# A change to a kernel

A Trainium2 kernel in raw Bass. Each change is traced through the code before it is run; then its result is given, and at the end why.

## The inputs

From the reference program:

~~~python
D_MODEL = 2048
BATCH = 1
SEQ = 256
DEPTH = 2
CHUNK = 64
QBLOCK = 128
N_A_LAYERS = DEPTH // 2
N_B_LAYERS = DEPTH - N_A_LAYERS
EXPAND = 2
W_A = EXPAND * D_MODEL
POOL_WINDOWS = (2, 4, 8, 16)
N_POOL_GROUPS = len(POOL_WINDOWS)
G_A = W_A // N_POOL_GROUPS
N_HEADS = 16
QK_NOPE = 128
QK_ROPE = 64
QK_HEAD = QK_NOPE + QK_ROPE
V_HEAD = 128
KV_LORA = 512
Q_LORA = 512
W_B = N_HEADS * V_HEAD
ROPE_THETA = 10000.0
EPS = 1e-6
DEPTH_2 = 1
HEAD_DIM = 64
A_HEADS = 16
A_KV_HEADS = 2
WINDOW = 128
BLOCK = 128
B_HEADS = 16
KV_RANK = 256
IDX_HEADS = 16
IDX_DIM = 64
TOPK_MAX = 256
NUM_BUCKETS = 32
MAX_DISTANCE = 128
D_FF = 5632
CONV_WIDTH = 3
NEG_INF = -1e30
IDX_SCALE = IDX_DIM ** -0.5 * IDX_HEADS ** -0.5
MIX_WIDTH = (A_HEADS + B_HEADS) * HEAD_DIM
A_Q = A_HEADS * HEAD_DIM
A_KV = A_KV_HEADS * HEAD_DIM
B_Q = B_HEADS * HEAD_DIM
I_Q = IDX_HEADS * IDX_DIM
IN_WIDTH = A_Q + 2 * A_KV + B_Q + KV_RANK + I_Q + IDX_DIM + IDX_HEADS
_drawn_inputs = setup_inputs
def setup_inputs(seed=0):
    out = dict(first_inputs(seed))
    for name, value in second_inputs(seed + 1).items():
        if name != "x":
            out[name + "_2"] = value
    return out
def setup_inputs(seed=0):
    import zlib
    import numpy as np
    out = dict(_drawn_inputs(seed))
    spreads = {}
    factors = {'a_norm_g': 3.294,
     'a_scale': 4.562,
     'kv_norm_g': 8.0,
     'kv_latent_g': 8.0,
     'k_norm_g': 8.0,
     'b_norm_g': 8.0,
     'b_q_latent_g': 8.0,
     'b_q_norm_g': 8.0,
     'norm_attn_2': 17.196,
     'attn_sinks_2': 64.0,
     'kv_norm_2': 64.0,
     'norm_ffn_2': 33.792,
     'conv_b_2': 62.104,
     'norm_final_2': 7.812,
     'b_mod_2': 3.54,
     'rel_bias_2': 8.0}
    for name, (base, spread) in spreads.items():
        noise = np.random.default_rng([zlib.crc32(name.encode()), seed]).standard_normal(out[name].shape)
        drawn = base * np.exp(spread * noise) if base else spread * noise
        out[name] = __import__('jax').numpy.asarray(drawn.astype(out[name].dtype))
    for name, factor in factors.items():
        out[name] = (out[name] * factor).astype(out[name].dtype)
    return out
~~~

## The kernel

This version passes the check below. Parts that the changes do not touch are left out, as marked.

~~~python
from contextlib import ExitStack, contextmanager
import numpy as np
import concourse.bass as bass
from concourse import mybir
F32 = mybir.dt.float32
F32R = mybir.dt.float32r
I32 = mybir.dt.int32
ALU = mybir.AluOpType
ACT = mybir.ActivationFunctionType
AX = mybir.AxisListType
P = 128
TOK = 256
HALVES = TOK // P
D = 2048
KD = D // P
# ... lines 16 to 22 left out
HEADS = 16
NOPE, ROPE, VD, LORA = 128, 64, 128, 512
QK = NOPE + ROPE
CHUNK = 64
PAIRS = HEADS // 2
HD = 64
TILES = HEADS * HD // P
# ... lines 30 to 33 left out
DFF = 5632
KF = DFF // P
FBLOCKS = DFF // 512
IDX_SCALE = HD ** -0.5 * HEADS ** -0.5
COL_QA, COL_KA, COL_VA, COL_QB, COL_C, COL_QI, COL_KW = 0, 1024, 1152, 1280, 2304, 2560, 3584
KW = HD + HEADS
T_KA, T_VA, T_QB, T_C, T_QI = COL_KA // P, COL_VA // P, COL_QB // P, COL_C // P, COL_QI // P
PROJ = COL_KW // P
N_VEC = 29
RING = 4
AHEAD = 3
SLAB_K = 2
SLAB_N = 512
SLAB = SLAB_K * SLAB_N
SC = P + TOK
V_A_NORM, V_A_SCALE, V_KV_NORM, V_KV_LAT, V_B_NORM, V_Q_LAT = 0, 16, 48, 64, 68, 84
V_NORM_ATTN, V_C, V_KV_NORM2, V_KN, V_QN, V_KR, V_QR, V_KRS, V_QRS = 88, 104, 120, 122, 123, 124, 125, 126, 127
V_BMOD, V_NORM_FFN, V_NORM_FIN, V_CONV, V_CONVB = 128, 224, 240, 256, 256 + 3 * KF
V_ROWS = V_CONVB + KF
# ... lines 53 to 57 left out
def constants():
# ... lines 59 to 72 left out
    parts["inv_freq"] = np.tile(np.float32(10000.0) ** (-np.arange(0, ROPE, 2, dtype=np.float32) / np.float32(ROPE)), 4)[:, None]
    parts["rope_sign"] = np.where(np.arange(P) % ROPE < ROPE // 2, -1.0, 1.0)[:, None]
    parts["head_rows"] = q // ROPE == np.arange(2)[None]
    n = TOK - 1 - np.arange(SC)
# ... lines 77 to 79 left out
    onehot = np.zeros((P, SC))
    onehot[bucket[n >= 0], np.arange(SC)[n >= 0]] = 1
# ... lines 82 to 87 left out
class Count:
    def __init__(self):
        self.base, self.k, self.i, self.per = 0, 0, None, 0
    def enter(self, i, per):
        self.i, self.per, self.base, self.k = i, per, self.base + self.k, 0
    def leave(self, n):
        assert self.k == self.per, (self.k, self.per)
# ... lines 95 to 100 left out
    def total(self):
        assert self.i is None
        return self.base + self.k
    def slot(self, ring):
        assert self.i is None or self.per % ring == 0
        return (self.base + self.k) % ring
    def turn(self, ring, add=0):
# ... lines 108 to 112 left out
        for c, per in counts:
# ... lines 114 to 117 left out
def two_block_kernel(nc, t, out, cols):
    fixed = ExitStack()
    with fixed:
# ... lines 121 to 125 left out
        h_hi = sb("h_hi", [P, KD, TOK], F32R)
        h_lo = sb("h_lo", [P, KD, TOK], F32R)
        raw = [sb(f"raw{s}", [P, SLAB]) for s in range(RING)]
        w_hi = [sb(f"w_hi{s}", [P, SLAB], F32R) for s in range(RING)]
        w_lo = [sb(f"w_lo{s}", [P, SLAB], F32R) for s in range(RING)]
        tmp = [sb(f"tmp{s}", [P, 4, TOK]) for s in range(2)]
        table = sb("table", [P, t["consts"].shape[1]])
# ... lines 133 to 142 left out
        rel = sb("rel", [BUCKETS, 2 * HEADS])
        lines = sb("lines", [2 * HEADS, SC])
        cos = sb("cos", [P, TOK])
        sin = sb("sin", [P, TOK])
        def tab(name, a=0, b=None, rows=P):
            lo, hi = cols[name]
            return table[0:rows, lo + a:(hi if b is None else lo + b)]
# ... lines 150 to 154 left out
        bias_lines = nc.dram_tensor("bias_lines", [2 * HEADS, P, SC], F32)
# ... lines 156 to 158 left out
        with ExitStack() as scope:
            x_tok = sb("x_tok", [P, HALVES, D], F32, scope)
            rows = [sb(f"vec_rows{s}", [P, P], F32, scope) for s in range(4)]
# ... lines 162 to 172 left out
        with ExitStack() as scope:
# ... lines 174 to 177 left out
            gate_b = sb("gate_b", [P, HEADS, TOK], F32, scope)
# ... lines 179 to 181 left out
            kr_sq = sb("kr_sq", [ROPE, TOK], F32, scope)
# ... lines 183 to 191 left out
            m_prob = sb("m_prob", [P, 2, SC], F32, scope)
            m_probT = sb("m_probT", [P, 2, SC], F32, scope)
# ... lines 194 to 201 left out
        with ExitStack() as scope:
            proj = sb("proj", [P, PROJ, TOK], F32, scope)
            bias = sb("bias", [P, HEADS, TOK], F32, scope)
# ... lines 205 to 208 left out
            wi_tok = sb("wi_tok", [P, HALVES, HEADS], F32, scope)
            lat_hi = sb("lat_hi", [P, 2, TOK], F32R, scope)
            lat_lo = sb("lat_lo", [P, 2, TOK], F32R, scope)
            kb = sb("kb", [P, TILES, TOK], F32, scope)
            vb_tok = sb("vb_tok", [P, HALVES, HEADS * HD], F32, scope)
            prob = [sb(f"prob{s}", [P, 2, SC], F32, scope) for s in range(AHEAD)]
            probT = [sb(f"probT{s}", [P, 2, SC], F32, scope) for s in range(2)]
            sinks = sb("sinks", [P, HEADS], F32, scope)
            idx, idx_work = probT[0][:, 0, :], probT[1][:, 0, :]
            sel = sb("sel", [P, SC], F32, scope)
# ... lines 219 to 233 left out
        raw_landed = [sem(f"raw_landed{s}") for s in range(RING)]
# ... lines 235 to 238 left out
        ident_in, table_in, vec_in, x_in, rel_in, pos_in, bias_in, bias_out, sinks_in = map(sem, (
            "ident_in", "table_in", "vec_in", "x_in", "rel_in", "pos_in", "bias_in", "bias_out", "sinks_in"))
        const_set, x_turned, vec_turned, vec_ready, line_sum, line_ready = map(sem, (
            "const_set", "x_turned", "vec_turned", "vec_ready", "line_sum", "line_ready"))
# ... lines 243 to 269 left out
        def query_parts(tile, split):
            w = tile[:, 0:SLAB_K * 2 * QK].rearrange("p (k n) -> p k n", k=SLAB_K)
            if split:
                return [w[:, :, a:b].rearrange("p k (e c) -> p k e c", e=2) for a, b in ((0, 2 * NOPE), (2 * NOPE, 2 * QK))]
            w = w.rearrange("p k (e c) -> p k e c", e=2)
            return [w[:, :, :, 0:NOPE], w[:, :, :, NOPE:QK]]
# ... lines 276 to 280 left out
        @block.sync
        def _(sp):
            slabs = Count()
            def load(src, k, n):
                sp.wait_ge(lo_ready, slabs.value(1))
                s = slabs.slot(RING)
                sp.dma_start(raw[s][:, 0:k * n].rearrange("p (k n) -> p k n", k=k),
                             src.rearrange("(k p) n -> p k n", p=P)).then_inc(raw_landed[s], 16)
                slabs.step()
            def stream(w, rows, row0, col0, n=SLAB_N):
                for r in range(0, rows, SLAB_K * P):
                    load(w[bass.ds(row0 + r, SLAB_K * P), bass.ds(col0, n)], SLAB_K, n)
            ident_cols = slice(*cols["ident"])
# ... lines 294 to 299 stand in the diff
                for half in range(2):
                    stream(a_in, D, 0, g * G_A + half * SLAB_N)
                for half in range(2):
                    stream(a_in, D, 0, g * G_A + (W_A + half * SLAB_N))
                for half in range(2):
                    stream(a_group, G_A, g * G_A, half * SLAB_N)
                for m in range(4):
                    stream(a_out, G_A, g * G_A, m * SLAB_N)
            stream(t["kv_w_a"], D, 0, 0)
            load(t["kv_w_a"][:, LORA:LORA + ROPE], KD, ROPE)
            stream(t["b_w_in"][0], D, 0, 0)
            with loop(sp, 2, [(slabs, 16)]) as i:
                for m in range(2):
# ... lines 313 to 316 left out
            with loop(sp, PAIRS // 2, [(slabs, 8)]) as i:
                pair(i * 2)
                pair(i * 2 + 1)
            for w in (t["b_w_out"][0],):
                with loop(sp, 2, [(slabs, 16)]) as i:
# ... lines 322 to 324 left out
            with loop(sp, 3, [(slabs, 16)]) as i:
# ... lines 326 to 330 left out
            for w in (t["w_uk_2"], t["w_uv_2"]):
                for r in range(RANK // P):
                    sp.wait_ge(lo_ready, slabs.value(1))
                    s = slabs.slot(RING)
                    sp.dma_start(raw[s][:, :].rearrange("p (h d) -> p h d", d=HD),
                                 w[0, :, r * P:(r + 1) * P, :].rearrange("h p d -> p h d")).then_inc(raw_landed[s], 16)
                    slabs.step()
            for r in range(2):
                with loop(sp, 2, [(slabs, 8)]) as i:
# ... lines 340 to 349 left out
            with loop(sp, FBLOCKS // 2, [(slabs, 48)]) as i:
# ... lines 351 to 355 left out
            for m in range(4):
                sp.wait_ge(y_copied, m + 1)
                sp.dma_start(out_v[:, :, m * 512:(m + 1) * 512], y_tok[m % 2][:, :, :]).then_inc(y_stored[m % 2], 16)
            for s in range(2):
                sp.wait_ge(y_stored[s], 32)
        @block.gpsimd
        def _(gp):
# ... lines 363 to 392 left out
            def bias_mask(kind, n):
                gp.wait_ge(bias_in, 16 * (n + 1))
                gp.tensor_tensor(bias[:, :, :], bias[:, :, :],
                                 tab(kind).unsqueeze(1).broadcast_to([P, HEADS, TOK]), ALU.add).then_inc(bias_ready, 1)
            def scale(kind):
                for p in range(TILES):
                    gp.wait_ge(att[kind]["inv"], p + 1)
                    pr, inv = prob[p % AHEAD], a_inv[p % AHEAD]
                    for half, (lo, hi) in enumerate(((0, P), (P, SC))):
                        for e in range(2):
                            last = gp.tensor_scalar(pr[:, e, lo:hi], pr[:, e, lo:hi], inv[:, half, e:e + 1], 1.0, ALU.mult, ALU.mult)
# ... lines 404 to 409 left out
        def _(act):
            slabs, done, macros, groups, lats = (Count() for _ in range(5))
            def split(n):
                for _ in range(n):
                    s = slabs.slot(RING)
                    act.wait_ge(raw_landed[s], slabs.turn(RING, 1) * 16)
                    act.wait_ge(slab_used, slabs.value(1))
                    act.activation(w_hi[s][:, :], raw[s][:, :], ACT.Copy).then_inc(hi_ready, 1)
                    slabs.step()
            def split_queries(n):
                for _ in range(n):
                    s = slabs.slot(RING)
                    act.wait_ge(raw_landed[s], slabs.turn(RING, 1) * 16)
# ... lines 423 to 425 left out
                    last.then_inc(hi_ready, 1)
                    slabs.step()
            def product(n):
                done.step(n)
                act.wait_ge(slab_used, done.value(RING))
                s = macros.slot(2)
                return s
            def taken(ins):
                ins.then_inc(acc_taken[macros.slot(2)], 1)
                macros.step()
            vec_src = [
                (0, V_A_NORM, 16, t["a_norm_g"][0]), (0, V_A_SCALE, 32, t["a_scale"][0]), (0, V_KV_NORM, 16, t["kv_norm_g"]),
                (0, V_KV_LAT, 4, t["kv_latent_g"]), (0, V_B_NORM, 16, t["b_norm_g"][0]), (0, V_Q_LAT, 4, t["b_q_latent_g"][0]),
# ... lines 439 to 467 stand in the diff
                act.activation(buffers[m % 2][:, :, :], xT[:, 4 * m:4 * m + 4, :], ACT.Square).then_inc(sq_ready, 1)
                groups.step()
            def tiles_final(m):
                by = macros.total() - 4 + m
                act.wait_ge(acc_taken[by % 2], by // 2 + 2)
            def root():
                act.wait_ge(sq_summed, groups.value())
                act.activation(rms_std[:, :], rms_sum, ACT.Sqrt, bias=eps[:, :], scale=1.0 / D).then_inc(std_ready, 1)
            def squares(first=False):
                for m in range(4):
                    if first:
                        act.wait_ge(x_ready, m + 1)
# ... lines 480 to 485 stand in the diff
                for j in range(KD // 2):
                    norms.step()
                    act.wait_ge(norm_ready, norms.value())
                    x = tmp[j // 2 % 2][:, j % 2 * 2:j % 2 * 2 + 2, :]
                    if shift is None:
                        last = act.activation(hi[:, 2 * j:2 * j + 2, :], x, ACT.Copy)
                    else:
                        for n in range(2):
                            c = 2 * j + n
                            last = act.activation(hi[:, c, :], x[:, n, :], ACT.Identity, bias=mod[:, shift, c:c + 1])
                    last.then_inc(h_hi_ready, 1)
            squares(first=True)
            act.wait_ge(vec_ready, 1)
# ... lines 499 to 501 left out
            with loop(act, GROUPS, [(slabs, 56), (done, 56), (macros, 10), (pools, 2)]) as g:
                def pooled_hi(q):
                    pools.step()
                    act.wait_ge(pool_ready, pools.value())
                    act.activation(pool_hi[:, 4 * q:4 * q + 4, :], tmp[q][:, :, :], ACT.Copy).then_inc(pool_hi_ready, 1)
                def y_split(q):
                    act.wait_ge(acc_taken[macros.slot(2)], macros.turn(2, 2))
                    macros.step()
                    act.activation(y_hi[:, 4 * q:4 * q + 4, :], tmp[q][:, :, :], ACT.Copy).then_inc(y_hi_ready, 1)
# ... lines 511 to 535 left out
            def latent_split(a, hi, k):
                act.wait_ge(lat_stat, lats.value())
                act.activation(rms_std[:, :], lat_sum, ACT.Sqrt, bias=eps[:, :], scale=1.0 / (k * P)).then_inc(lat_std, 1)
                act.wait_ge(lat_norm, lats.value())
                act.activation(hi[:, :, :], a[:, 0:k, :], ACT.Copy).then_inc(lat_hi_ready, 1)
            def swap_halves(o, x):
                for n in range(2):
                    to, x0 = n * ROPE, x[n]
# ... lines 544 to 558 left out
            after_taken()
            act.activation(kr_sq[:, :], kr_raw[0:ROPE, :], ACT.Square)
            act.activation(kr_raw[ROPE:P, :], kr_raw[0:ROPE, :], ACT.Copy)
            swap_halves(kr_swap, (kr_raw, kr_raw)).then_inc(kr_ready, 1)
            latent_split(kq[0], c_hi, 4)
            split(8)
            act.wait_ge(lat_lo_ready, 1)
            latent(kq[0], kq[1])
            latent_split(kq[0], q_hi, 4)
            for m in range(4):
                split(8 if m < 3 else 6)
                if m == 3:
                    split_queries(2)
# ... lines 572 to 584 stand in the diff
                macros.step()
                act.wait_ge(m_pv, pairs.value(1))
                act.activation(vs[slot][:, :, :], acc[s][:, 2:4, :], ACT.Copy)
                act.activation(tmp[0][:, 0:2, :], acc[s][:, 0:2, :], ACT.Square).then_inc(m_ksq, 1)
            def m_stage_q():
                s = product(2)
                macros.step()
                act.activation(tmp[0][:, 2:4, :], acc[s][:, 0:2, :], ACT.Square)
                act.activation(qr_sq[:, :], acc[s][:, 2, :], ACT.Square).then_inc(m_sq, 1)
                return s
            def m_swap(s):
                act.wait_ge(m_qk, pairs.value(1))
                swap_halves(qr_swap, (acc[s][0:ROPE, 2, :], acc[s][ROPE:P, 2, :])).then_inc(m_swapped, 1)
                pairs.step()
            def m_roots():
                act.wait_ge(m_stat, pairs.value())
                act.activation(m_root[:, :], sums[:, 1, 0:8], ACT.Sqrt, bias=eps[:, :], scale=1.0 / QK).then_inc(m_std, 1)
# ... lines 602 to 606 left out
            def m_turn_in():
                act.wait_ge(m_turned, heads.value())
                act.activation(m_probT[:, :, :], sums[:, :, 0:SC], ACT.Copy).then_inc(m_turned_in, 1)
            def m_spread_in():
                act.wait_ge(m_spread, pairs.value())
                act.activation(m_kinv[:, :], sums[:, 1, :], ACT.Copy, scale=QK ** -0.5).then_inc(m_kinv_ready, 1)
            outs = Count()
            def m_hi(p):
                outs.step()
                act.wait_ge(m_out_ready, outs.value())
                act.activation(h_hi[:, bass.ds(p * 2, 2), :], m_out[:, :, :], ACT.Copy).then_inc(m_mix_hi, 1)
            def m_exps():
                act.wait_ge(m_max_ready, heads.value(1))
                for half, (lo, hi) in enumerate(((0, P), (P, SC))):
                    for a in range(2):
                        last = act.activation(m_prob[:, a, lo:hi], m_prob[:, a, lo:hi], ACT.Exp, bias=m_neg[:, half, a:a + 1],
# ... lines 623 to 632 left out
            m_spread_in()
            q_set = m_stage_q()
            m_exps()
            m_swap(q_set)
            with loop(act, PAIRS // 2 - 1, [(slabs, 8), (done, 8), (macros, 4), (pairs, 2), (heads, 2), (outs, 2)]) as i:
                for a in range(2):
                    split_queries(2)
                    m_roots()
                    m_turn_in()
                    split(2)
                    m_stage_k(a)
                    m_spread_in()
                    m_hi(i * 2 + a)
# ... lines 646 to 651 stand in the diff
            m_hi(PAIRS - 2)
            m_spread_in()
            m_exps()
            split(2)
            m_turn_in()
            split(1)
            m_hi(PAIRS - 1)
            split(1)
            split(28)
            done.step(32)
            macros.step(4)
            def bias_load(n):
# ... lines 664 to 671 stand in the diff
                for m in range(2):
                    split(8)
                    s = product(8)
# ... lines 675 to 684 stand in the diff
            def attention(kind):
                sm = att[kind]
                for step in range(TILES + 3):
                    if 0 <= step - 2 < TILES:
                        p = step - 2
                        act.wait_ge(sm["turned"], p + 1)
                        if p >= 2:
                            act.wait_ge(sm["pv"], p - 1)
                        act.activation(probT[p % 2][:, :, :], side[:, :, 0:SC], ACT.Copy).then_inc(sm["turned_in"], 1)
                    if step - 3 >= 0:
                        p = step - 3
                        act.wait_ge(sm["pv"], p + 1)
                        act.activation(h_hi[:, p + kind * TILES, :], sums[:, p % 2, 0:TOK], ACT.Copy).then_inc(sm["mix_hi"], 1)
                    if step < TILES:
                        pr, a = prob[step % AHEAD], step % AHEAD
                        act.wait_ge(sm["max"], step + 1)
                        for half, (lo, hi) in enumerate(((0, P), (P, SC))):
                            for e in range(2):
                                last = act.activation(pr[:, e, lo:hi], pr[:, e, lo:hi], ACT.Exp,
                                                      bias=a_neg[a][:, half, e:e + 1], accum_out=a_sum[a][:, half, e:e + 1])
                        if kind == 0:
# ... lines 706 to 711 stand in the diff
                if p >= AHEAD:
                    act.wait_ge(idx_added, p - AHEAD + 1)
                act.activation(prob[p % AHEAD][:, :, :], acc_banks[p % 2][:, :, 0:SC], ACT.Relu).then_inc(idx_relu, 1)
            for o in ([kb[:, 4 * n:4 * n + 4, :] for n in range(2)], [vb_tok[:, n, :] for n in range(2)]):
                done.step(2)
                act.wait_ge(slab_used, done.value(RING))
                for n in range(2):
                    s = macros.slot(2)
                    x = acc[s][:, :, :] if len(o[n].shape) == 3 else flat(acc[s][:, :, :])
                    taken(act.activation(o[n], x, ACT.Copy))
                split(2)
            split(16)
# ... lines 724 to 752 left out
            split(8 - RING)
# ... lines 754 to 761 left out
        def _(dve):
            slabs, done, macros, norms, lats, steps = (Count() for _ in range(6))
            dve.sem_inc(lo_ready, RING)
# ... lines 765 to 772 left out
            def split(n):
                for _ in range(n):
                    s = slabs.slot(RING)
                    dve.wait_ge(hi_ready, slabs.value(1))
                    dve.tensor_tensor(w_lo[s][:, :], raw[s][:, :], f32(w_hi[s][:, :]), ALU.subtract).then_inc(lo_ready, 1)
                    slabs.step()
            def split_queries(n):
                for _ in range(n):
                    s = slabs.slot(RING)
# ... lines 782 to 786 left out
            def product(n):
                done.step(n)
                dve.wait_ge(slab_used, done.value(RING))
# ... lines 790 to 793 left out
            def col(c, n=1, rows=P):
                return vec[0:rows, c:c + n]
# ... lines 796 to 800 left out
            split(RING)
# ... lines 802 to 805 left out
            def norm(gain, shift=None, inv=True, hi=h_hi, lo=h_lo):
                first = h_lows.total()
                def part(j):
                    return tmp[j // 2 % 2][:, j % 2 * 2:j % 2 * 2 + 2, :]
                def scaled(j):
                    if j >= 4:
                        dve.wait_ge(h_lo_ready, first + j - 3)
# ... lines 813 to 819 left out
                def low(j):
# ... lines 821 to 823 left out
                    if shift is None:
                        last = dve.tensor_tensor(lo[:, c:c + 2, :], part(j), f32(hi[:, c:c + 2, :]), ALU.subtract)
                    else:
                        for n in range(2):
                            last = dve.scalar_tensor_tensor(lo[:, c + n, :], part(j)[:, n, :], mod[:, shift, c + n:c + n + 1],
# ... lines 829 to 857 left out
            dve.wait_ge(table_in, 16)
            pools, ys = Count(), Count()
            with loop(dve, GROUPS, [(slabs, 56), (done, 56), (macros, 10), (pools, 2), (ys, 2), (steps, 6), (mods, 1)]) as g:
                window = (g * g * g + g * 5) // 3 + 2
                def pool(q):
# ... lines 863 to 866 left out
                    link(dve.tensor_tensor(tmp[q][:, :, :], csum[:, :, PAD:PAD + TOK],
                                           csum[:, :, bass.ds(PAD - window, TOK)], ALU.subtract))
                    rc0 = cols["rcount"][0]
                    rcount = table[:, bass.ds(g * PAD + rc0, PAD)].unsqueeze(1).broadcast_to([P, 4, PAD])
                    link(dve.tensor_tensor(first16[:, :, :], tmp[q][:, :, 0:PAD], rcount, ALU.mult))
                    dve.tensor_tensor(first16[:, :, :], first16[:, :, :], acc[s][:, :, 0:PAD], ALU.subtract)
                    dve.scalar_tensor_tensor(tmp[q][:, :, :], tmp[q][:, :, :], table[:, bass.ds(g + cols["rwindow"][0], 1)],
# ... lines 874 to 876 left out
                    dve.tensor_copy(tmp[q][:, :, 0:PAD], first16[:, :, :]).then_inc(pool_ready, 1)
                def pooled_lo(q):
                    pools.step()
                    dve.wait_ge(pool_hi_ready, pools.value())
                    c = slice(4 * q, 4 * q + 4)
                    dve.tensor_tensor(pool_lo[:, c, :], tmp[q][:, :, :], f32(pool_hi[:, c, :]), ALU.subtract).then_inc(pool_lo_ready, 1)
                def gate(q):
                    s = product(4)
                    for n in range(4):
                        last = dve.scalar_tensor_tensor(tmp[q][:, n, :], acc[s][:, n, :], vec[:, bass.ds(g * 8 + (V_A_SCALE + 4 * q + n), 1)],
                                                        gate_a[:, 4 * q + n, :], ALU.mult, ALU.mult)
                    taken(last)
                def y_low(q):
                    ys.step()
                    dve.wait_ge(y_hi_ready, ys.value())
                    c = slice(4 * q, 4 * q + 4)
                    dve.tensor_tensor(y_lo[:, c, :], tmp[q][:, :, :], f32(y_hi[:, c, :]), ALU.subtract).then_inc(y_lo_ready, 1)
# ... lines 894 to 918 left out
            norm(lambda c: col(V_KV_NORM + c), inv=False, hi=hk_hi, lo=hk_lo)
# ... lines 920 to 923 left out
            inv4 = rms_inv[:, :].unsqueeze(1).broadcast_to([P, 4, TOK])
            def latent(a, k, gain, hi, lo, src=None):
# ... lines 926 to 933 left out
                dve.tensor_tensor(lo[:, :, :], a[:, 0:k, :], f32(hi[:, :, :]), ALU.subtract).then_inc(lat_lo_ready, 1)
# ... lines 935 to 938 left out
            taken(dve.tensor_tensor(kr_raw[0:ROPE, :], acc[s][0:ROPE, 0, :], rms_inv[0:ROPE, :], ALU.mult))
# ... lines 940 to 961 left out
            def rope_keys():
# ... lines 963 to 965 left out
                dve.scalar_tensor_tensor(kr_rot[:, :], kr_raw[:, :], col(V_KR), cos[:, :], ALU.mult, ALU.mult)
                link(dve.scalar_tensor_tensor(kr_swap[:, :], kr_swap[:, :], col(V_KRS), sin[:, :], ALU.mult, ALU.mult))
                dve.tensor_tensor(kr_rot[:, :], kr_rot[:, :], kr_swap[:, :], ALU.add).then_inc(kr_done, 1)
            dve.wait_ge(line_sum, 1)
            dve.tensor_copy(lines[:, :], side[0:2 * HEADS, 1, 0:SC]).then_inc(line_ready, 1)
            for m in range(4):
# ... lines 972 to 981 left out
                taken(dve.tensor_tensor(tmp[m % 2][:, :, :], acc[s][:, :, :], inv4, ALU.mult))
            take_mod(4)
            pairs, heads = Count(), Count()
            def m_take_q(slot):
# ... lines 986 to 989 left out
                taken(dve.scalar_tensor_tensor(qr[slot][:, :], acc[s][:, 2, :], col(V_QR), cos[:, :], ALU.mult, ALU.mult))
                link(dve.scalar_tensor_tensor(qr_swap[:, :], qr_swap[:, :], col(V_QRS), sin[:, :], ALU.mult, ALU.mult))
                dve.tensor_tensor(qr[slot][:, :], qr[slot][:, :], qr_swap[:, :], ALU.add).then_inc(m_qk, 1)
            def m_take_k(slot):
# ... lines 994 to 996 left out
                sq = tmp[0][0:ROPE, 0:2, :]
                dve.tensor_tensor(sq, sq, kr_sq[:, :].unsqueeze(1).broadcast_to([ROPE, 2, TOK]), ALU.add).then_inc(m_folded, 1)
# ... lines 999 to 1001 left out
            def row_max(mx, pr):
                dve.tensor_reduce(mx[:, 0, :], pr[:, :, 0:P], AX.X, ALU.max)
                link(dve.tensor_reduce(mx[:, 1, :], pr[:, :, P:SC], AX.X, ALU.max))
            def scale_rows(pr, inv):
                dve.tensor_tensor(pr[:, :, 0:P], pr[:, :, 0:P], inv[:, 0, :].unsqueeze(2).broadcast_to([P, 2, P]), ALU.mult)
                return dve.tensor_tensor(pr[:, :, P:SC], pr[:, :, P:SC], inv[:, 1, :].unsqueeze(2).broadcast_to([P, 2, TOK]), ALU.mult)
            def m_soft():
# ... lines 1009 to 1011 left out
                for e in range(2):
                    for half, (lo, n) in enumerate(((0, P), (P, TOK))):
                        last = dve.scalar_tensor_tensor(m_prob[:, e, lo:lo + n], side[:, e, lo:lo + n], m_rinv[:, 4 + 2 * e + half:5 + 2 * e + half],
                                                        m_kinv[:, e * TOK:e * TOK + n], ALU.mult, ALU.mult)
                link(last)
                link(dve.tensor_tensor(m_prob[:, :, :], m_prob[:, :, :], tab("chunk_mask").unsqueeze(1).broadcast_to([P, 2, SC]), ALU.add))
# ... lines 1018 to 1029 left out
            def m_low(p):
                dve.wait_ge(m_mix_hi, outs.value())
                dve.tensor_tensor(h_lo[:, bass.ds(p * 2, 2), :], m_out[:, :, :], f32(h_hi[:, bass.ds(p * 2, 2), :]), ALU.subtract)\
# ... lines 1033 to 1063 left out
            m_low(PAIRS - 1)
            split(1 + 4)
            add_product(8, 0)
            for m in range(1, 4):
                split(8)
                add_product(8, 4 * m)
            dve.wait_ge(mod_ready, 6)
            dve.scalar_tensor_tensor(gain2[:, :], mod[:, 4, :], 1.0, col(V_NORM_FFN, KD), ALU.add, ALU.mult)
            link(dve.scalar_tensor_tensor(gain1[:, :], mod[:, 1, :], 1.0, col(V_NORM_ATTN, KD), ALU.add, ALU.mult))
            norm_root()
            norm(lambda c: gain1[:, c:c + 1], shift=0)
            take_mod(5)
            with loop(dve, 3, [(slabs, 16), (done, 16), (macros, 2)]) as i:
# ... lines 1077 to 1088 stand in the diff
            dve.tensor_copy(ki_dup[:, :], side[:, 1, 0:TOK])
            wi = sums[:, 0, 0:2 * P].rearrange("p (h n) -> p h n", h=2)
            dve.tensor_scalar(wi_tok[:, :, :], wi[:, :, HD:KW], IDX_SCALE, None, ALU.mult).then_inc(side_taken, 1)
            dve.wait_ge(sinks_in, 16)
            def attention(kind):
                sm = att[kind]
                def softmax(p):
                    dve.wait_ge(sm["score"], p + 1)
                    if p >= AHEAD:
                        dve.wait_ge(sm["turned"], p - AHEAD + 1)
                    a, sc = p % AHEAD, acc_banks[p % 2]
                    pr, heads = prob[a], slice(2 * p, 2 * p + 2)
                    dve.scalar_tensor_tensor(pr[:, :, 0:P], sc[:, :, 0:P], HD ** -0.5, bias[:, heads, P:TOK], ALU.mult, ALU.add)
                    link(dve.scalar_tensor_tensor(pr[:, :, P:SC], sc[:, :, P:SC], HD ** -0.5, bias[:, heads, :], ALU.mult, ALU.add))
                    if kind == 1:
                        link(dve.tensor_tensor(pr[:, :, :], pr[:, :, :], sel[:, :].unsqueeze(1).broadcast_to([P, 2, SC]), ALU.add))
                    row_max(a_max[a], pr)
                    if kind == 0:
                        sink = sinks[:, heads].unsqueeze(1).broadcast_to([P, 2, 2])
# ... lines 1108 to 1116 left out
                def mix_low(p):
                    dve.wait_ge(sm["mix_hi"], p + 1)
                    c = p + kind * TILES
                    dve.tensor_tensor(h_lo[:, c, :], sums[:, p % 2, 0:TOK], f32(h_hi[:, c, :]), ALU.subtract).then_inc(sm["mix_lo"], 1)
# ... lines 1121 to 1130 left out
            link(dve.tensor_copy(idx[:, P:SC], tab("causal_mask")))
            halves = ((0, slice(0, P)), (1, slice(P, SC)))
# ... lines 1133 to 1182 left out
            def ff_conv(i):
                ffs.step()
                s = product(8)
                def tap(w, n):
                    return vec[:, bass.ds(i * 4 + (V_CONV + w * KF + n), 1)]
# ... lines 1188 to 1223 left out
            for m in range(4):
                if m >= 2:
                    dve.wait_ge(fin_turned, m - 1)
                for n in range(4):
                    last = dve.scalar_tensor_tensor(tmp[m % 2][:, n, :], xT[:, 4 * m + n, :], col(V_NORM_FIN + 4 * m + n),
# ... lines 1229 to 1231 left out
        def _(pe):
            slabs, macros, groups, h_groups, lats = (Count() for _ in range(5))
            pe.sem_inc(slab_used, RING)
# ... lines 1235 to 1238 left out
            def w_slot(k, n):
                s = slabs.slot(RING)
                hi = w_hi[s][:, 0:k * n].rearrange("p (k n) -> p k n", k=k)
                lo = w_lo[s][:, 0:k * n].rearrange("p (k n) -> p k n", k=k)
                pe.wait_ge(lo_ready, slabs.value(RING + 1))
                return hi, lo
# ... lines 1245 to 1249 left out
            def gemm(n_slabs, x_hi, x_lo, tiles, k=SLAB_K, n=SLAB_N, before=None, x0=0):
                a = acc[set_free()]
                for s in range(n_slabs):
                    hi, lo = w_slot(k, n)
                    if before:
                        before(s)
                    for i, (c0, rows) in enumerate(tiles):
                        o = a[0:rows, i, :]
                        for kk in range(k):
                            x = s * k + kk + x0
                            first = s == 0 and kk == 0 and i % 2 == 0
                            end = s == n_slabs - 1 and kk == k - 1 and (i % 2 == 1 or i == len(tiles) - 1)
                            mm(o, hi[:, kk, c0:c0 + rows], x_hi[:, x, :], start=first)
                            mm(o, hi[:, kk, c0:c0 + rows], x_lo[:, x, :])
                            last = mm(o, lo[:, kk, c0:c0 + rows], x_hi[:, x, :], stop=end)
                    last.then_inc(slab_used, 1)
                    slabs.step()
            four = [(i * P, P) for i in range(4)]
            def sum_squares(k_tiles, o, x, first, end):
                for n in range(k_tiles):
                    last = mm(o, ones[:, 0:P], x[:, n, :], start=first and n == 0, stop=end and n == k_tiles - 1)
                return last
            def norm_sums(buffers=tmp):
# ... lines 1273 to 1276 left out
            def h_ready(base):
                def before(s):
                    pe.wait_ge(h_lo_ready, base + s + 1)
                return before
# ... lines 1281 to 1292 left out
            pe.wait_ge(vec_in, 16 * N_VEC)
            for r, n in enumerate((P, P, P, V_ROWS - 3 * P)):
                last = pe.transpose(side[:, 0, r * P:r * P + n], rows[r][0:n, :], ident[0:n, 0:n])
# ... lines 1296 to 1304 left out
            with loop(pe, GROUPS, [(slabs, 56), (macros, 10), (pools, 2), (ys, 2), (mods, 1)]) as g:
                for m in range(4):
                    gemm(8, h_hi, h_lo, four, before=h_ready(0))
# ... lines 1308 to 1313 left out
                for m in range(2):
                    gemm(4, pool_hi, pool_lo, four, before=pooled)
                pools.step(2)
                for m in range(4):
                    gemm(4, y_hi, y_lo, four, before=gated)
                ys.step(2)
                mod_sum()
            gemm(8, hk_hi, hk_lo, four, before=h_ready(8))
            norm_sums(kq)
            gemm(1, hk_hi, hk_lo, [(0, ROPE)], k=KD, n=ROPE)
            def latent_sum(x, k):
                lats.step()
                pe.wait_ge(lat_sq, lats.value())
                sum_squares(k, lat_sum, x, True, True).then_inc(lat_stat, 1)
            latent_sum(kq[1], 4)
            gemm(8, h_hi, h_lo, four, before=h_ready(16))
            latent_sum(kq[1], 4)
            pe.wait_ge(rel_in, 16)
            pe.wait_ge(table_in, 16)
            pe.wait_ge(mod_ready, 5)
            mm(side[0:2 * HEADS, 1, 0:SC], rel[:, :], tab("onehot", rows=BUCKETS), start=True, stop=True).then_inc(line_sum, 1)
            with loop(pe, 2, [(slabs, 16), (macros, 2)]) as i:
                for m in range(2):
                    gemm(8, h_hi, h_lo, four)
            pe.wait_ge(line_ready, 1)
# ... lines 1339 to 1343 left out
            def m_keys(between=None):
                a = acc[set_free()]
                for s in range(2):
                    hi, lo = w_slot(2, 512)
                    for e in range(2):
                        for kk in range(2):
                            x = 2 * s + kk
                            c = slice(e * (NOPE + VD), e * (NOPE + VD) + NOPE)
                            mm(a[:, e, :], hi[:, kk, c], c_hi[:, x, :], start=s == 0 and kk == 0 and e == 0)
                            mm(a[:, e, :], hi[:, kk, c], c_lo[:, x, :])
                            mm(a[:, e, :], lo[:, kk, c], c_hi[:, x, :], stop=s == 1 and kk == 1 and e == 1)
                    for half in range(HALVES):
                        o = a[:, 2 + half, :].rearrange("p (e d) -> p e d", e=2)
                        tok = slice(half * P, (half + 1) * P)
                        for kk in range(2):
                            x = 2 * s + kk
                            v_hi = hi[:, kk, :].rearrange("p (e d) -> p e d", e=2)[:, :, NOPE:NOPE + VD]
                            v_lo = lo[:, kk, :].rearrange("p (e d) -> p e d", e=2)[:, :, NOPE:NOPE + VD]
# ... lines 1362 to 1368 left out
            def m_queries(before=None):
                gemm(2, q_hi, q_lo, four[0:3], n=2 * QK, before=before)
            def m_sums(first=False):
# ... lines 1372 to 1374 left out
                if not first:
                    pe.wait_ge(m_kinv_ready, heads.value())
                for e in range(4):
                    for half in range(HALVES):
                        tok = slice(half * P, (half + 1) * P)
                        o = sums[:, 1, 2 * e + half:2 * e + half + 1]
                        mm(o, tmp[0][:, e, tok], ones[:, 0:1], start=e == 0 and half == 0)
# ... lines 1382 to 1384 left out
            def turn(o, pr):
                for e in range(2):
                    for b in range(3):
                        c = slice(b * P, (b + 1) * P)
                        last = pe.transpose(o[:, e, c], pr[:, e, c], ident)
                return last
            def weigh(o, v0, v1, pT, start, stop):
                mm(o[:, 0:P], v0, pT[:, 0:P], start=start)
                mm(o[:, P:TOK], v0, pT[:, P:2 * P])
                return mm(o[:, P:TOK], v1, pT[:, 2 * P:SC], stop=stop)
# ... lines 1395 to 1397 left out
            def m_output(slot):
                pe.wait_ge(m_turned_in, heads.value())
                for e in range(2):
                    d = slice(e * VD, (e + 1) * VD)
                    last = weigh(sums[:, 0, e * TOK:(e + 1) * TOK], vs[slot][:, 0, d], vs[slot][:, 1, d], m_probT[:, e, :], e == 0, e == 1)
                last.then_inc(m_pv, 1)
            def m_scores(slot):
                pe.wait_ge(m_qk, pairs.value(1))
                for e in range(2):
                    for half, (lo, n) in enumerate(((0, P), (P, TOK))):
                        tok = slice(half * P, (half + 1) * P)
                        o = side[:, e, lo:lo + n]
                        mm(o, kq[slot][:, 2 + e, tok], kq[slot][:, e, 0:n], start=half == 0)
                        r = slice(e * ROPE, (e + 1) * ROPE)
# ... lines 1412 to 1421 left out
            m_keys(lambda: m_sums(first=True))
# ... lines 1423 to 1439 left out
                if s == 0:
                    pe.wait_ge(mix_lo, PAIRS - 1)
                if s == 4:
                    m_turn()
                if s == 5:
                    m_output(1)
                if s == 7:
                    pe.wait_ge(mix_lo, PAIRS)
            gemm(8, h_hi, h_lo, four, before=last_pair)
            for m in range(1, 4):
                gemm(8, h_hi, h_lo, four)
            norm_sums()
            mod_sum()
# ... lines 1453 to 1460 stand in the diff
            for n in range(2):
                mm(side[:, 0, n * TOK:(n + 1) * TOK], tab(f"dup{n}"), proj[:, T_KA, :], start=n == 0, stop=n == 1)
            for half in range(HALVES):
                tok = slice(half * P, (half + 1) * P)
                last = pe.transpose(side[:, 1, tok], proj[:, T_VA, tok], ident)
            last.then_inc(side_done, 1)
            gemm(2, h_hi, h_lo, [(0, KW)], k=8, n=KW)
            pe.wait_ge(acc_taken[(macros.total() - 1) % 2], (macros.total() - 1) // 2 + 2)
            pe.wait_ge(side_taken, 1)
            mm(side[:, 1, 0:TOK], tab("dup0", rows=HD), kiwi[0:HD, :], start=True, stop=True)
            pe.wait_ge(std_ready, 3)
            for half in range(HALVES):
                tok = slice(half * P, (half + 1) * P)
# ... lines 1474 to 1478 left out
            def tile_scores(o, q, k):
                for e in range(2):
                    d = slice(e * HD, (e + 1) * HD)
                    mm(o[:, e, 0:P], q[d, 0:P], k[d, 0:P], start=True)
                    last = mm(o[:, e, P:SC], q[d, P:TOK], k[d, :], stop=True)
# ... lines 1484 to 1523 left out
            for r in range(2):
                hi, lo = w_slot(1, SLAB)
                for i in range(TILES):
                    o = acc[sets[i // 4]][:, i % 4, :]
                    c = slice(i * P, (i + 1) * P)
                    mm(o, hi[:, 0, c], lat_hi[:, r, :], start=r == 0 and i % 2 == 0)
                    mm(o, hi[:, 0, c], lat_lo[:, r, :])
                    last = mm(o, lo[:, 0, c], lat_hi[:, r, :], stop=r == 1 and i % 2 == 1)
# ... lines 1532 to 1534 left out
            for r in range(2):
                hi, lo = w_slot(1, SLAB)
                for half in range(HALVES):
                    tok = slice(half * P, (half + 1) * P)
                    for b in range(2):
                        o = acc_banks[sets[half]][:, b, :]
                        c = slice(b * 512, (b + 1) * 512)
                        mm(o, lat_hi[:, r, tok], hi[:, 0, c], start=r == 0)
                        mm(o, lat_hi[:, r, tok], lo[:, 0, c])
# ... lines 1544 to 1547 left out
            with loop(pe, 2, [(slabs, 8), (macros, 2)]) as i:
                for m in range(2):
                    gemm(4, h_hi, h_lo, four)
# ... lines 1551 to 1554 left out
            with loop(pe, 2, [(slabs, 8), (macros, 2)]) as i:
                for m in range(2):
                    gemm(4, h_hi, h_lo, four, x0=TILES)
            norm_sums()
            ffs = Count()
            def ff_up(before=None):
                for m in range(2):
                    gemm(8, h_hi, h_lo, four, before=before)
            def ff_down(a):
                ffs.step()
                pe.wait_ge(f_lo_ready, ffs.value())
                for m in range(4):
                    gemm(2, f_hi[a], f_lo[a], four)
# ... lines 1568 to 1576 left out
            for m in range(4):
# ... lines 1578 to 1580 left out
                for half in range(HALVES):
                    for n in range(4):
                        last = pe.transpose(acc_banks[m % 2][:, half, n * P:(n + 1) * P], tmp[m % 2][:, n, half * P:(half + 1) * P], ident)
                last.then_inc(fin_turned, 1)
INPUTS = ("x", "positions", "a_norm_g", "a_w_in", "a_w_group", "a_scale", "a_w_out", "kv_norm_g", "kv_w_a", "kv_latent_g",
          "kv_w_b", "k_norm_g", "b_norm_g", "b_w_in", "b_q_latent_g", "b_w_q_b", "b_q_norm_g", "b_w_out", "c_2",
          "w_mod_2", "b_mod_2", "norm_attn_2", "w_in_2", "attn_sinks_2", "kv_norm_2", "w_uk_2", "w_uv_2", "rel_bias_2",
          "w_out_2", "norm_ffn_2", "w_up_2", "conv_w_2", "conv_b_2", "w_down_2", "norm_final_2")
def kernel(**inputs):
# ... lines 1590 to 1592 left out
    consts, cols = constants()
    arrays = {name: np.ascontiguousarray(inputs[name]) for name in INPUTS}
    arrays["consts"] = consts
# ... lines 1596 to 1601 left out
~~~

## The check

Each version is built for the chip and then run in the instruction-level simulator with its race detector on. The run must end, and the outputs must be finite and agree with the reference within bounds. A version can fail by a data race, a semaphore race, a deadlock, NaN or inf, wrong values, a read of memory that it has not written, or a refusal by the build. The simulator fills memory that was never written with NaN and refuses most reads of bytes that still belong to an earlier tile.

## Change 1, to the kernel above

~~~diff
--- before.py
+++ after.py
@@ -294,6 +294,19 @@
             assert ident_cols.start == 0
             sp.dma_start(table[:, ident_cols], t["consts"][:, ident_cols]).then_inc(ident_in, 16)
             sp.dma_start(x_tok[:, :, :], t["x"][0].rearrange("(h p) d -> p h d", p=P)).then_inc(x_in, 16)
+            taps = t["conv_w_2"][0].rearrange("w (r c) -> (w r) c", c=P)
+            sp.dma_start(rows[2][:, :], taps[0:P, :]).then_inc(vec_in, 16)
+            sp.dma_start(rows[3][0:3 * KF - P, :], taps[P:3 * KF, :]).then_inc(vec_in, 16)
+            sp.dma_start(rows[3][3 * KF - P:4 * KF - P, :], t["conv_b_2"][0].rearrange("(r c) -> r c", c=P)).then_inc(vec_in, 16)
+            for row, swapped, g in ((V_KR, V_KRS, t["k_norm_g"]), (V_QR, V_QRS, t["b_q_norm_g"][0])):
+                for rep in range(2):
+                    sp.dma_start(rows[0][row:row + 1, rep * ROPE:(rep + 1) * ROPE], g[NOPE:QK].unsqueeze(0)).then_inc(vec_in, 16)
+                    for half in range(2):
+                        lo = rep * ROPE + half * (ROPE // 2)
+                        frm = NOPE + (1 - half) * (ROPE // 2)
+                        sp.dma_start(rows[0][swapped:swapped + 1, lo:lo + ROPE // 2],
+                                     g[frm:frm + ROPE // 2].unsqueeze(0)).then_inc(vec_in, 16)
+            sp.dma_start(table[:, P:], t["consts"][:, P:]).then_inc(table_in, 16)
             a_in, a_out = t["a_w_in"][0], t["a_w_out"][0]
             a_group = t["a_w_group"][0].rearrange("g c d -> (g c) d")
             with loop(sp, GROUPS, [(slabs, 56)]) as g:
@@ -439,29 +452,10 @@
                 (0, V_NORM_ATTN, 16, t["norm_attn_2"][0]), (0, V_C, 16, t["c_2"][0]), (0, V_KV_NORM2, 2, t["kv_norm_2"][0]),
                 (0, V_KN, 1, t["k_norm_g"][0:NOPE]), (0, V_QN, 1, t["b_q_norm_g"][0, 0:NOPE]),
                 (1, 0, 96, t["b_mod_2"][0]), (1, 96, 16, t["norm_ffn_2"][0]), (1, 112, 16, t["norm_final_2"])]
-            n_vec = 0
             for r, at, n, v in vec_src:
                 act.dma_start(rows[r][at:at + n, :], v.rearrange("(r c) -> r c", c=P)).then_inc(vec_in, 16)
-                n_vec += 1
-            taps = t["conv_w_2"][0].rearrange("w (r c) -> (w r) c", c=P)
-            act.dma_start(rows[2][:, :], taps[0:P, :]).then_inc(vec_in, 16)
-            act.dma_start(rows[3][0:3 * KF - P, :], taps[P:3 * KF, :]).then_inc(vec_in, 16)
-            act.dma_start(rows[3][3 * KF - P:4 * KF - P, :], t["conv_b_2"][0].rearrange("(r c) -> r c", c=P)).then_inc(vec_in, 16)
-            n_vec += 3
-            for row, swapped, g in ((V_KR, V_KRS, t["k_norm_g"]), (V_QR, V_QRS, t["b_q_norm_g"][0])):
-                for rep in range(2):
-                    act.dma_start(rows[0][row:row + 1, rep * ROPE:(rep + 1) * ROPE], g[NOPE:QK].unsqueeze(0)).then_inc(vec_in, 16)
-                    for half in range(2):
-                        lo = rep * ROPE + half * (ROPE // 2)
-                        frm = NOPE + (1 - half) * (ROPE // 2)
-                        act.dma_start(rows[0][swapped:swapped + 1, lo:lo + ROPE // 2],
-                                      g[frm:frm + ROPE // 2].unsqueeze(0)).then_inc(vec_in, 16)
-                    n_vec += 3
-            act.dma_start(table[:, P:], t["consts"][:, P:]).then_inc(table_in, 16)
             act.dma_start(rel[:, :], t["rel_bias_2"][:, :]).then_inc(rel_in, 16)
             act.dma_start(pos[:, :], t["positions"][0:1, :].broadcast_to([P, TOK])).then_inc(pos_in, 16)
-            assert n_vec == N_VEC
-            split(RING)
             def square(m, buffers=tmp):
                 if m >= 2:
                     act.wait_ge(sq_summed, groups.value(-1))
@@ -480,6 +474,8 @@
                     else:
                         tiles_final(m)
                     square(m)
+                if first:
+                    split(RING)
                 root()
             norms = Count()
             def h_split(shift=None, hi=h_hi):
@@ -572,13 +568,15 @@
                 done.step(8)
                 after_taken()
                 act.activation(gate_b[:, 4 * m:4 * m + 4, :], tmp[m % 2][:, :, :], ACT.Silu).then_inc(gate_ready, 1)
-                if m == 0:
-                    act.wait_ge(line_ready, 1)
-                    act.dma_start(bias_lines[:, :, :], lines[:, :].unsqueeze(1).broadcast_to([2 * HEADS, P, SC])).then_inc(bias_out, 16)
                 if m == 1:
                     act.wait_ge(angle_ready, 1)
                     act.activation(sin[:, :], angle[:, 0, :], ACT.Sin)
                     act.activation(cos[:, :], angle[:, 1, :], ACT.Sin).then_inc(trig_ready, 1)
+            def bias_store(n):
+                h = slice(n * HEADS // 2, (n + 1) * HEADS // 2)
+                act.dma_start(bias_lines[h, :, :], lines[h, :].unsqueeze(1).broadcast_to([HEADS // 2, P, SC])).then_inc(bias_out, 16)
+            act.wait_ge(line_ready, 1)
+            bias_store(0)
             pairs = Count()
             def m_stage_k(slot):
                 s = product(2)
@@ -646,6 +644,7 @@
                     q_set = m_stage_q()
                     m_exps()
                     m_swap(q_set)
+            bias_store(1)
             split(2)
             m_roots()
             m_turn_in()
@@ -664,8 +663,9 @@
                 act.dma_start(bias[:, :, :], bass.AP(tensor=bias_lines, offset=n * HEADS * P * SC + P - 1,
                                                      ap=[[SC - 1, P], [P * SC, HEADS], [1, TOK]])).then_inc(bias_in, 16)
             squares()
-            act.wait_ge(bias_out, 16)
+            act.wait_ge(bias_out, 32)
             bias_load(0)
+            bias_store(2)
             act.dma_start(sinks[:, :], t["attn_sinks_2"][0:1, :].broadcast_to([P, HEADS])).then_inc(sinks_in, 16)
             h_split(0)
             with loop(act, 3, [(slabs, 16), (done, 16), (macros, 2)]) as i:
@@ -675,10 +675,12 @@
                     taken(act.activation(proj[:, bass.ds(i * 8 + m * 4, 4), :], acc[s][:, :, :], ACT.Copy))
             act.activation(tmp[0][:, 0:2, :], proj[:, T_C:T_C + 2, :], ACT.Square).then_inc(lat_sq, 1)
             lats.step()
-            split(8)
+            bias_store(3)
+            split(4)
+            latent_split(tmp[1], lat_hi, 2)
+            split(4)
             s = product(8)
             taken(act.activation(proj[:, 24:28, :], acc[s][:, :, :], ACT.Copy))
-            latent_split(tmp[1], lat_hi, 2)
             s = product(2)
             taken(act.activation(kiwi[:, :], acc[s][0:KW, 0, :], ACT.Copy))
             split(2)
@@ -706,6 +708,7 @@
                             last = act.activation(a_exp[a][:, :, :], a_gap[a][:, :, :], ACT.Exp)
                         last.then_inc(sm["exp"], 1)
             attention(0)
+            act.wait_ge(bias_out, 64)
             bias_load(1)
             for p in range(TILES):
                 act.wait_ge(idx_dots, p + 1)
@@ -1077,12 +1080,13 @@
                 split(16)
                 done.step(16)
                 macros.step(2)
-            split(8)
+            split(4)
             latent(tmp[1], 2, V_KV_NORM2, lat_hi, lat_lo, src=lambda n: proj[:, T_C + n, :])
-            split(2)
+            split(4)
             dve.wait_ge(side_done, 1)
             dve.tensor_copy(flat(ka_dup[:, :, :]), side[:, 0, :])
             dve.tensor_copy(flat(va_tok[:, :, :]), side[:, 1, 0:TOK]).then_inc(side_taken, 1)
+            split(2)
             done.step(8 + 2)
             macros.step(2)
             dve.wait_ge(side_done, 2)
@@ -1453,8 +1457,7 @@
             with loop(pe, 3, [(slabs, 16), (macros, 2)]) as i:
                 for m in range(2):
                     gemm(8, h_hi, h_lo, four, before=h_ready(24))
-            gemm(8, h_hi, h_lo, four)
-            latent_sum(tmp[0], 2)
+            gemm(8, h_hi, h_lo, four, before=lambda s: s == 2 and latent_sum(tmp[0], 2))
             by = macros.total() - 2
             pe.wait_ge(acc_taken[by % 2], by // 2 + 2)
             pe.wait_ge(mod_ready, 7)
~~~

### Trace

1. Hunks in order.
- SP: gains 15 DMAs on `vec_in` into `rows[0]`, `rows[2]`, `rows[3]`, and `table[:, P:]` on `table_in`.
- ACT start: loses those DMAs, the `n_vec` count and the early `split(RING)`.
- `squares`: `split(RING)` now stands between the four `square(m)` calls and `root()`.
- ACT gate loop: the single `bias_lines` store goes. `bias_store(n)` stores 8 rows; stores 0 and 1 are issued around the pair phase.
- `bias_load(0)` waits for `bias_out` 32; store 2 follows it.
- Store 3 follows the latent square; `split(8)` becomes 4 + 4 with `latent_split` between, ahead of the `proj[:, 24:28, :]` copy.
- `bias_load(1)` waits for 64.
- DVE: `split(8)`, latent, `split(2)` become 4, latent, 4, side copies, 2.
- PE: `latent_sum(tmp[0], 2)` moves inside the last projection gemm, at s == 2.

2. Vector rows. Does the total still reach `pe.wait_ge(vec_in, 16 * N_VEC)`? `vec_src` has 3+3+3+2+3 = 14 entries. SP adds 3 taps and bias transfers, then 2 gains × 2 reps × 3 = 12. The sum is 29 = N_VEC. The wait asks for every increment, so mixing two issuing queues leaves no subset that can satisfy it. Completion order between them is irrelevant.

3. Do SP and ACT write the same bytes of `rows`? In `rows[0]` ACT fills rows 0 to 123, the last being V_KN 122 and V_QN 123. SP fills 124 to 127. In `rows[3]` SP fills 0:4 (3*44-128 = 4) and 4:48, and V_ROWS - 384 = 48. All disjoint. The `rows` parameter of `stream` is local to that function, so SP's body still sees the outer list in the printed lines. `g` and `half` are rebound before their next use. The operands are the same SBUF and DRAM patterns, and an HWDGE queue on SP takes plain copies by the Trainium skill's page on DMA. `table[:, P:]` is disjoint from the ident columns if ident is 0:P, and waiters still see 16.

4. Early split. ACT `square(m)` waits `x_ready` m+1, and for m ≥ 2 `sq_summed`. Could DVE be stuck in its own `split(RING)` on `hi_ready` before producing `x_ready`? DVE's lines 796 to 800 precede its `split(RING)` and 802 to 805 follow it; both are left out. Five lines before fit the x copies first, matching PE's printed order, in which the `vec_in` wait and the vec transposes follow omitted lines 1281 to 1292. The x copies before the split cannot be confirmed from print. If they stood after it, ACT would wait for x and DVE for ACT. No printed line shows that.

5. Same place, PE side: does `sq_summed` need anything DVE does after its split? PE sums first, then needs `vec_in`, which comes from DMAs with no waits, then transposes into `side`. The printed `act.wait_ge(vec_ready, 1)` comes after `squares(first=True)`, so ACT asks nothing of the vec copy before splitting. After the squares, ACT splits slabs 0 to 3 with `slab_used` seeded by RING, and DVE follows. The square tiles in `tmp` are not touched by the split. PE's intermediate lines 1296 to 1304 are left out.

6. Bias stores. Stores 0, 1, 2, 3 take rows 0:8, 8:16, 16:24, 24:32 of `lines` (HEADS 16), covering all 32. Each has [8, 128, 384] on both sides, with a broadcast source, which may repeat. `lines` is written by DVE before `line_ready`, and `act.wait_ge(line_ready, 1)` stands before store 0. DVE reaches that copy before its own gate loop, so moving the ACT wait later blocks nobody.

7. Is `bias_out` 32 ambiguous, given that two DMAs in flight share it? At that wait only stores 0 and 1 have been issued, so 32 means both have fully landed. Store 2 is issued after the wait. `bias_load(0)` reads up to 127 + 127*383 + 255 = 49023 inside a head of 49152 elements, heads 0 to 15. Store 2 writes heads 16 to 23, disjoint in DRAM. The 64 wait needs all four stores before `bias_load(1)` reads heads 16 to 31. Closed by the two waits.

8. Slab phase at the last projection. ACT and DVE run RING = 4 slabs ahead: both begin with `split(RING)` and ACT later prints `split(8 - RING)`. Number the final gemm's slabs 0 to 7, the KW slabs 8 and 9, and the next 10 onward. When the three-trip loop ends, slabs 0 to 3 are split.

9. PE at s == 2: `w_slot` is satisfied, since slab 2 is already split. `latent_sum` then waits `lat_sq`. Does ACT's square depend on later PE work? ACT's last loop `product(8)` needs only the previous gemm's slabs. The square is issued before `split(4)`, so `lat_sq` arrives. Slabs 0 and 1 need `set_free`, whose acc set is two macros back and was taken by ACT in the loop.

10. ACT `split(4)` handles slabs 4 to 7; slab 7 needs slab 3 used. PE passes s = 2 and 3 without needing slab 4. ACT then reaches `latent_split` and waits `lat_stat`, already on its way from PE. DVE has done slabs 4 to 7 and is in `latent`. Sqrt gives `lat_std`, DVE gives `lat_norm`, ACT copies into `lat_hi`, DVE subtracts. Each `lats` counter still steps once before its wait. There is no cycle.

11. Then both `split(4)` calls take slabs 8 to 11, slab 11 needing slab 7 used; PE has slabs 4 to 7 available. DVE waits `side_done` 1: PE finishes the gemm, waits the earlier `acc_taken` and `mod_ready` 7 (DVE did `take_mod(5)` before the loop), and fills `side`. None of it needs slab 12. DVE's `split(2)` takes 12 and 13 after ACT's, which follows the kiwi copy, after PE's KW gemm on slabs 8 and 9. That gemm comes before PE's `side_taken` wait. `side_taken` is now issued earlier, not later. DVE still splits ten slabs and ACT 4+4+2.

12. PSUM of the interleaved sum. Does `start=True` on `lat_sum` clear the open acc group? The Trainium skill's PSUM page says a first matmul clears the whole bank over its quadrants. The definition of `lat_sum` is left out. It cannot sit in `side` safely: before the change PE wrote `side` with no wait on ACT's read of `lat_sum`. An acc bank would need an `acc_taken` handshake; `latent_sum` has none and uses no macro. The two `sums` banks fit. The wi transposes into `sums[:, 0]` come after `acc_taken` of the kiwi macro, which follows `latent_split` on ACT, so that read has ended.

13. Buffers of the latent. ACT writes `tmp[0]` from `proj` tiles 18 and 19 as before. DVE reads those tiles in `latent` and writes `tmp[1]`; the path square, `lat_sq`, PE, `lat_stat`, ACT's Sqrt, `lat_std` orders ACT's proj writes before it. The `proj[:, 24:28, :]` copy, now later on ACT, touches other tiles and still follows `product(8)`. `rms_std` is rewritten after the root's readers in DVE's norm, long finished. Nothing collides.

14. Weighing. Every printed count closes: 29 vector DMAs, `bias_out` 32 and 64, slabs 4+4+2. The riskiest new access is the mid-gemm `lat_sum` write, closed by `lat_sq` before it and by its bank lying outside acc, inferred from the missing handshake. The residual risk is a deadlock at the start if the hidden DVE x copies followed `split(RING)`. The forecast is a pass.

Verdict before the run: it passes the check (chance of passing: 82 in 100).

### Result

The version passed the check.

## Why change 1 passed

A near version failed with a data race:

~~~text
RaceCondition: Single-core race (core 0)
WRITE(table) without proper synchronization with prior op WRITE(table) that updates table_in to 16, but this WRITE only waited on table_in >= 0. Both are SDMA packets (numbered per (queue, engine) ring, over the whole run, in the order their producers registered them): prior is packets on HWDGE queue of SP (qSPDynamicHW) engines 0,1,2,3,4,5,6,7,8,9,10,11,12,13,14,15 (#8 on engine 0); current is packets on HWDGE queue of SP (qSPDynamicHW) engines 0,1,2,3,4,5,6,7,8,9,10,11,12,13,14,15 (#12 on engine 0): same ring (engine 0), but no packet from #8 up to (not including) #12 carries DMB or WB, and  [cut]
[cut]
~~~

From that version to this one:

~~~diff
--- before.py
+++ after.py
@@ -306,6 +306,6 @@
                         frm = NOPE + (1 - half) * (ROPE // 2)
                         sp.dma_start(rows[0][swapped:swapped + 1, lo:lo + ROPE // 2],
-                                      g[frm:frm + ROPE // 2].unsqueeze(0)).then_inc(vec_in, 16)
-                    sp.dma_start(table[:, P:], t["consts"][:, P:]).then_inc(table_in, 16)
+                                     g[frm:frm + ROPE // 2].unsqueeze(0)).then_inc(vec_in, 16)
+            sp.dma_start(table[:, P:], t["consts"][:, P:]).then_inc(table_in, 16)
             a_in, a_out = t["a_w_in"][0], t["a_w_out"][0]
             a_group = t["a_w_group"][0].rearrange("g c d -> (g c) d")
~~~

The easiest break is in the moved block: `sp.dma_start(table[:, P:], t["consts"][:, P:]).then_inc(table_in, 16)` stands outside the `row`, `rep` and `half` loops on SP. It therefore writes those bytes once, and `table_in` goes from 0 to 16, the value that `dve.wait_ge(table_in, 16)` and `pe.wait_ge(table_in, 16)` ask for.

The near version held this line inside `for rep`, so it ran 2 × 2 = 4 times. The message shows it: on SP's queue the ident, x, two taps and one bias transfers are #0 to #4, the first rep's three row transfers #5 to #7, the first table write #8. Three more row transfers later comes the second, #12. Both write the same bytes, and the second "only waited on table_in >= 0". The deciding rule is in the message, and the Trainium skill's page on DMA agrees: one queue does not order two DMAs' writes, only a completion wait does.

The rest holds too. `vec_in` gets 14 + 3 + 12 = 29 increments of 16, equal to `16 * N_VEC`, all into disjoint bytes of `rows` (rows 124 to 127 are each filled by several transfers, in disjoint columns). `bias_out` is awaited at 32 with only stores 0 and 1 issued, and at 64 with all four. PE's `latent_sum` at s == 2 needs `lat_sq`, which ACT issues before `split(4)`.

On a chip. No chip run of this version is shown, and a pass in the simulator leaves that open.

The trace in hindsight. The forecast was right. Steps 2 and 3 decided it for the moved transfers: 29 increments, disjoint destinations, and `table[:, P:]` written with "waiters still see 16". Steps 7 to 11 closed the split stores and the slab phases. 

Step 12 rests on a guess: the definition of `lat_sum` is left out, and its bank was inferred from a missing handshake. Steps 4 and 5 rest on left-out DVE and PE lines. The pass settles in the simulator the start-up deadlock feared in step 4 and the clash feared in step 12. Which bank `lat_sum` occupies is still not printed.

To carry over. When a group of DMAs moves to another engine's queue, recount how often each line runs at its new loop depth: a transfer repeated into the same bytes races with itself unless its completion is awaited, and the one queue does not order the writes.
